# A change to a kernel

A Trainium2 kernel in Tile. Each change is traced through the code before it is run; then its result is given, and at the end why.

## The inputs

From the reference program:

~~~python
D_MODEL = 1024
BATCH = 1
SEQ = 256
DEPTH = 2
GRID_W = 64
CTX_LEN = 256
N_MIXERS = 2
HEAD_DIM = 64
N_HEADS = D_MODEL // HEAD_DIM
DECAY_LORA = 64
AAA_LORA = 64
GATE_LORA = 128
CONV_W = 3
N_EXPERTS = 16
N_GROUPS = 4
EXPERTS_PER_GROUP = N_EXPERTS // N_GROUPS
TOP_K = 2
EXPERT_DIM = 512
N_RWKV = (DEPTH + N_MIXERS - 1) // N_MIXERS
N_SCONV = DEPTH // N_MIXERS
RMS_EPS = 1e-6
GN_EPS = 64e-5
L2_EPS = 1e-12
kernel_name = 'hybrid_rwkv7_shortconv_grouped_moe_prefix_dit'
_drawn_inputs = setup_inputs
def setup_inputs(seed: int = 0) -> dict:
    key = jax.random.key(seed)
    ks = iter(jax.random.split(key, 48))
    def nrm(shape, scale):
        return scale * jax.random.normal(next(ks), shape, jnp.float32)
    def uni(shape, lo, hi):
        return jax.random.uniform(next(ks), shape, jnp.float32, lo, hi)
    d, na, nb = D_MODEL, N_RWKV, N_SCONV
    inv = d ** -0.5
    return {
        'x': nrm((BATCH, SEQ, d), 1.0),
        'c': nrm((BATCH, d), 1.0),
        'ctx': nrm((BATCH, CTX_LEN, d), 1.0),
        'c_ctx': nrm((d,), 1.0),
        'ada_w': nrm((DEPTH, d, 6 * d), 0.5 * inv),
        'ada_b': nrm((DEPTH, 6 * d), 0.01),
        'norm_g': 1.0 + nrm((DEPTH, 2, d), 0.02),
        'rw_mu': uni((na, 6, d), 0.0, 1.0),
        'rw_w_rkv': nrm((na, 3, d, d), inv),
        'rw_w0': uni((na, 2, d), -6.0, -1.0),
        'rw_w1': nrm((na, 2, d, DECAY_LORA), inv),
        'rw_w2': nrm((na, 2, DECAY_LORA, d), 0.1 * DECAY_LORA ** -0.5),
        'rw_a0': nrm((na, 2, d), 0.1),
        'rw_a1': nrm((na, 2, d, AAA_LORA), inv),
        'rw_a2': nrm((na, 2, AAA_LORA, d), 0.5 * AAA_LORA ** -0.5),
        'rw_g1': nrm((na, d, GATE_LORA), inv),
        'rw_g2': nrm((na, GATE_LORA, d), GATE_LORA ** -0.5),
        'rw_k_k': 0.85 + nrm((na, d), 0.05),
        'rw_k_a': 1.0 + nrm((na, d), 0.05),
        'rw_r_k': nrm((na, N_HEADS, HEAD_DIM), 0.1),
        'rw_gn_w': 1.0 + nrm((na, d), 0.02),
        'rw_gn_b': nrm((na, d), 0.01),
        'rw_w_o': nrm((na, d, d), inv),
        'sc_w_in': nrm((nb, d, 3 * d), inv),
        'sc_conv': nrm((nb, CONV_W, d), CONV_W ** -0.5),
        'sc_w_out': nrm((nb, d, d), inv),
        'router_w': nrm((d, N_EXPERTS), inv),
        'router_b': nrm((N_EXPERTS,), 0.01),
        'moe_w_gate': nrm((DEPTH, N_EXPERTS, d, EXPERT_DIM), inv),
        'moe_w_up': nrm((DEPTH, N_EXPERTS, d, EXPERT_DIM), inv),
        'moe_w_down': nrm((DEPTH, N_EXPERTS, EXPERT_DIM, d), EXPERT_DIM ** -0.5),
        'final_g': 1.0 + nrm((d,), 0.02),
    }
def setup_inputs(seed=0):
    import zlib
    import numpy as np
    out = dict(_drawn_inputs(seed))
    spreads = {}
    factors = {'rw_w1': 8.0,
     'rw_w2': 4.591,
     'rw_r_k': 3.033,
     'rw_gn_w': 11.347,
     'rw_gn_b': 40.907,
     'final_g': 23.84}
    for name, (base, spread) in spreads.items():
        noise = np.random.default_rng([zlib.crc32(name.encode()), seed]).standard_normal(out[name].shape)
        drawn = base * np.exp(spread * noise) if base else spread * noise
        out[name] = __import__('jax').numpy.asarray(drawn.astype(out[name].dtype))
    for name, factor in factors.items():
        out[name] = (out[name] * factor).astype(out[name].dtype)
    return out
~~~

## The kernel

This version passes the check below. Parts that the changes do not touch are left out, as marked.

~~~python
# ... lines 1 to 3 stand in the diff
import concourse.tile as tile
from concourse import mybir
F32 = mybir.dt.float32
F32R = mybir.dt.float32r
AF = mybir.ActivationFunctionType
ALU = mybir.AluOpType
AX = mybir.AxisListType
PSUM = bass.MemoryType.PSUM
DRAM = bass.MemoryType.DRAM
D = 1024
T = 256
TC = 256
TT = T + TC
P = 128
NB = D // P
CH = 64
NCH = TT // CH
E = 16
FE = 512
# ... lines 23 to 28 stand in the diff
       ("rb", 16)]
VO = {}
NV = 0
# ... lines 32 to 40 stand in the diff
    CO[_n] = NC
    NC += _w
def _constants():
    c = np.zeros((P, NC), np.float32)
    p = np.arange(P)
    r = p % 64
    def put(name, a):
        a = np.broadcast_to(np.asarray(a, np.float32).reshape(a.shape[0], -1), (P, dict(_CN)[name]))
        c[:, CO[name]:CO[name] + a.shape[1]] = a
    s = np.arange(64)
    one = np.ones((P, 64))
# ... lines 52 to 59 stand in the diff
                           np.concatenate([one, r[:, None] >= s[None]], 1)], 1))
    put("hsel", np.stack([p < 64, p >= 64], 1))
    put("sel", np.stack([p % 32 == 0, p % 32 == 1], 1))
    put("one2", np.ones((P, 2)))
    put("ones", np.ones((P, P)))
    put("tri", p[:, None] < p[None])
    put("iota", np.broadcast_to(p[None], (P, P)))
    put("gidx", np.broadcast_to(4.0 - np.tile(np.arange(4), 2)[None], (P, 8)))
    put("eidx", np.broadcast_to(16.0 - np.tile(np.arange(16), 2)[None], (P, 32)))
    return c
class Kern:
    def __init__(self, tc, nc, io):
        self.tc, self.nc, self.io = tc, nc, io
    def split(self, hi, lo, src):
        self.nc.scalar.copy(hi, src)
        self.nc.vector.tensor_sub(lo, src, hi.bitcast(F32))
    def mm3(self, out, lhs, rhs, start, stop):
        mm = self.nc.tensor.matmul
        mm(out, lhs[0], rhs[0], start=start, stop=False)
        mm(out, lhs[0], rhs[1], start=False, stop=False)
        mm(out, lhs[1], rhs[0], start=False, stop=stop)
    def v(self, name, i=0, n=1):
        return self.vec[:, VO[name] + i:VO[name] + i + n]
    def k(self, name, a=0, b=None):
        w = dict(_CN)[name]
        t, o = (self.cst, 0) if CO[name] < NC1 else (self.cst2, NC1)
        return t[:, CO[name] - o + a:CO[name] - o + (w if b is None else b)]
# ... lines 87 to 89 left out
        ring = self.ring if self.nw % (nb + ne) < nb else self.extra
# ... lines 91 to 99 left out
    def ada(self, l, cg):
# ... lines 101 to 113 left out
        nc.vector.tensor_add(self.mod[l][:, cg * 4:cg * 4 + 4, :],
                             p2[:, 0:8].rearrange("p (q n) -> p q n", n=2),
                             self.v("ada_b", l * 48 + cg * 4, 4).unsqueeze(2).broadcast_to([P, 4, 2]))
    def rms_scale(self, dst, src, n, pool, psum):
# ... lines 118 to 120 left out
        for fb in range(NB):
# ... lines 122 to 133 left out
        for t in range(nt):
            nc.tensor.transpose(pb[:, t * P:t * P + P], rs[:, 2 * t:2 * t + 1].broadcast_to([P, P]), self.k("ident"))
        for fb in range(NB):
# ... lines 137 to 143 left out
    def setup(self, es):
# ... lines 145 to 147 left out
        self.ring = es.enter_context(tc.tile_pool(name="ring", bufs=2))
# ... lines 149 to 152 left out
        self.cst = keep.tile([P, NC1], F32, name="cst")
        nc.scalar.dma_start(self.cst, io["cst"][:, :NC1])
# ... lines 155 to 163 left out
    def rwkv_proj(self):
        tc, nc, io = self.tc, self.nc, self.io
        with ExitStack() as es:
# ... lines 167 to 169 left out
            tmp = es.enter_context(tc.tile_pool(name="p1tmp", bufs=2))
# ... lines 171 to 174 left out
            x = xsp.tile([P, NB, TT], F32, tag="xs", name="x")
# ... lines 176 to 178 left out
            xn = big.tile([P, NB, TT], F32, name="xn")
            xx = big.tile([P, NB, TT], F32, name="xx")
            self.rms_scale(x, x, TT, tmp, ps)
            al, bl = self.mod_cols(0, 0, 0, 0, "l0")
            ac, bc = self.mod_cols(0, 0, 0, 1, "c0")
            for fb in range(NB):
# ... lines 185 to 188 left out
                for lo, hi, w in ((0, TC, TC), (TC, TT, 64)):
# ... lines 190 to 196 left out
            def mixed(which, n):
                lo = TT - n
                hi_t = xsp.tile([P, NB, n], F32R, tag="xs", name=f"xh{which}")
                lo_t = xsp.tile([P, NB, n], F32R, tag="xs", name=f"xl{which}")
                for fb in range(NB):
                    t = tmp.tile([P, TT], F32, tag="mix", name="mix")[:, :n]
# ... lines 203 to 213 left out
            def defer(*gens):
                for g in list(pend):
                    if next(g, 0) == 0:
                        pend.remove(g)
                for g in gens:
                    if next(g, 0) != 0:
                        pend.append(g)
            def proj_fm(which, wi, n, done):
                xh, xl = mixed(which, n)
                for half in range(2):
                    for q in range(2):
                        wh, wl = wsplit(self.wpiece(io["rk"][wi, half][:, 2048 * q:2048 * q + 2048]))
                        wh = wh.rearrange("p (f k m) -> p f k m", f=2, k=NB)
                        wl = wl.rearrange("p (f k m) -> p f k m", f=2, k=NB)
                        for f in range(2):
                            fb = half * 4 + q * 2 + f
# ... lines 230 to 234 left out
            def k_done(fb, pt):
                kt = tmp.tile([P, TT], F32, tag="ko", name="ko", bufs=3)
                nc.vector.tensor_copy(kt, pt)
                nc.scalar.dma_start(self.k_d[fb], kt)
                sq = tmp.tile([P, TT], F32, tag="mix", name="ksq")
                nc.scalar.activation(sq, pt, AF.Square, scale=self.v("k_k", fb))
                yield 1
# ... lines 242 to 250 left out
                nc.scalar.copy(rx, rn.unsqueeze(2).broadcast_to([P, 8, 64]))
                yield 1
                rb = ps2.tile([P, 512], F32, tag="n", name="rnps")
                for t in range(4):
                    nc.tensor.transpose(rb[:, t * P:t * P + P],
                                        rx[:, 2 * t:2 * t + 2, :].rearrange("p a b -> p (a b)"), self.k("ident"))
                kk = tmp.tile([P, TT], F32, tag="kko", name="kko")
                nc.vector.scalar_tensor_tensor(kk, kt, self.v("k_k", fb), rb, op0=ALU.mult, op1=ALU.mult)
                nc.scalar.dma_start(self.kk_d[fb], kk)
            def r_done(fb, pt):
                rt = tmp.tile([P, TT], F32, tag="ro", name="ro")[:, :T]
                nc.vector.tensor_copy(rt, pt)
                nc.scalar.dma_start(self.r_d[fb], rt)
                yield 1
            proj_fm(1, 1, TT, k_done)
            w1 = tmp.tile([P, NB, 3, P], F32, tag="lora1", name="lora1", bufs=1)
            nc.scalar.dma_start(w1, io["lora1"])
            for which, j in ((3, 0), (4, 1), (5, 2)):
                n = TT if j < 2 else T
# ... lines 270 to 281 left out
            proj_fm(0, 0, T, r_done)
            xh, xl = mixed(2, TT)
            for half in range(2):
                for q in range(2):
                    wh, wl = wsplit(self.wpiece(io["wv"][half][:, 2048 * q:2048 * q + 2048]))
                    wh = wh.rearrange("p (k m) -> p k m", k=NB)
                    wl = wl.rearrange("p (k m) -> p k m", k=NB)
                    for tt in range(4):
# ... lines 290 to 294 left out
                        vt = tmp.tile([P, 256], F32, tag="vo", name="vo")
                        nc.vector.tensor_copy(vt, pt)
                        o = half * 512 + q * 256
                        nc.scalar.dma_start(self.v_d[tt * P:tt * P + P, o:o + 256], vt)
    def rwkv_wkv(self, todo):
        tc, nc, io = self.tc, self.nc, self.io
        with ExitStack() as es:
            st = es.enter_context(tc.tile_pool(name="p2st", bufs=1))
            two = es.enter_context(tc.tile_pool(name="p2two", bufs=2))
            four = es.enter_context(tc.tile_pool(name="p2four", bufs=4))
            el = es.enter_context(tc.tile_pool(name="p2el", bufs=1))
            self.ps_ada = pp = es.enter_context(tc.tile_pool(name="p2pp", bufs=2, space=PSUM))
            pq_ = es.enter_context(tc.tile_pool(name="p2pq", bufs=4, space=PSUM))
# ... lines 308 to 313 left out
            al_bd = static([P, NCH, P], "al_bd")
            be_bd = static([P, NCH, P], "be_bd")
            ka_bd = static([P, NCH, P], "ka_bd")
            d_bd = static([P, NCH, P], "d_bd")
            ao_bd = static([P, NCH, P], "ao_bd")
            b_bd = [static([P, NCH, P], f"b_bd{i}") for i in range(4)]
            v_bd = [static([P, NCH, P], f"v_bd{i}") for i in range(2)]
            at_bd = [static([P, NCH, P], f"at_bd{i}", None) for i in range(4)]
            s_bd = [[static([P, P], f"s_bd{d}{i}") for i in range(2)] for d in range(2)]
            peb = [static([P, NCH, 65], f"peb{d}", 1.0) for d in range(2)]
            a_d = static([P, 32, 32], "a_d")
            a_l = static([P, 32, 32], "a_l", None)
            t_l = static([P, 16, 32], "t_l", None)
            t_d = static([P, 32, 16], "t_d", None)
            rst = static([P, NCH, 64], "rst", 1.0)
            nc.gpsimd.memset(rst[:, :, 0:1], 0.0)
            kah = st.tile([P, NB], F32, name="kah")
            kai = st.tile([P, NB], F32, name="kai")
            nc.vector.tensor_scalar_mul(kah, self.v("k_a", 0, 8), 0.5)
            nc.vector.tensor_scalar(kai, kah, -1.0, 1.0, op0=ALU.mult, op1=ALU.add)
            wah = st.tile([P, 32], F32, name="wah")
            nc.vector.tensor_scalar_mul(wah, self.v("w0", 0, 32), 0.5)
            def halves(fn):
                for h in range(2):
                    fn(h, slice(64 * h, 64 * h + 64))
            def c64(t):
                return t.rearrange("p (c t) -> p c t", t=64)
            def pcopy(out, in_):
                nc.gpsimd.tensor_scalar_mul(out, in_, 1.0)
            class Pair:
                pass
            def load(fb):
                q = Pair()
                q.fb = fb
                q.fs = fs = slice(fb * P, fb * P + P)
                q.kt = two.tile([P, TT], F32, tag="kt", name="kt", bufs=1)
# ... lines 350 to 388 stand in the diff
                pe = peb[d]
                incl = pe[:, :, 0:64] if d else pe[:, :, 1:65]
                excl = pe[:, :, 1:65] if d else pe[:, :, 0:64]
                tot = pe[:, :, 0:1] if d else pe[:, :, 64:65]
                nc.scalar.activation(incl, ls, AF.Exp, scale=-0.5 * CDEC)
                ex = ls
                nc.scalar.activation(ex, ls, AF.Exp, scale=0.5 * CDEC)
                kd = el.tile([P, TT], F32, tag="kd", name="kd")
                nc.vector.tensor_scalar(kd, at, kah[:, fb:fb + 1], kai[:, fb:fb + 1], op0=ALU.mult, op1=ALU.add)
                nc.vector.tensor_mul(kd, kd, q.kt)
                if d == 0:
                    pcopy(q.kdsum, kd[:, TC:])
                else:
                    nc.gpsimd.tensor_add(q.kdsum, q.kdsum, kd[:, TC:])
                    nc.vector.scalar_tensor_tensor(q.kdsum, q.kdsum, self.v("r_k", fb), q.rt,
                                                   op0=ALU.mult, op1=ALU.mult)
                yield
                halves(lambda h, hs: nc.gpsimd.tensor_mul(al_bd[hs, :, 64 * h:64 * h + 64][:, :, ::o],
                                                          c64(q.kk)[hs], excl[hs]))
                q.bk = bk = el.tile([P, NCH, 2, 64], F32, tag="bk", name="bk")
                nc.vector.scalar_tensor_tensor(at, at, 1.0, q.kk, op0=ALU.add, op1=ALU.mult)
                nc.vector.scalar_tensor_tensor(bk[:, :, 0, ::o], c64(at), 0.5, ex, op0=ALU.mult, op1=ALU.mult)
# ... lines 411 to 418 stand in the diff
                nc.vector.tensor_mul(rdl[:, :, 64:], c64(q.rt), incl[:, 4:8])
                q.rd[d] = [rdc, rdl]
                yield
# ... lines 422 to 429 stand in the diff
                    cs = slice(4 * g, 4 * g + 4)
                    pab = pq_.tile([P, 4, P], F32, tag="q", name="pab")
                    for j in range(4):
                        nc.tensor.matmul(pab[:, j], al_bd[:, 4 * g + j],
                                         q.bk[:, 4 * g + j].rearrange("p a t -> p (a t)"), start=True, stop=True)
                    nc.scalar.copy(q.apl[:, d, cs, :], pab[:, :, 0:64])
                    halves(lambda h, hs: nc.vector.tensor_mul(q.b[d][hs, cs, hs], pab[hs, :, 64:], mb[hs]))
                    yield
                    pat = pq_.tile([P, 4, P], F32, tag="q", name="pat")
                    for j in range(4):
                        nc.tensor.transpose(pat[:, j], al_bd[:, 4 * g + j], self.k("ident"))
                    nc.scalar.copy(q.at[d][:, cs], pat)
                    yield
                    for dst, stat, mk in ((q.gq[d][g], be_bd, "maskg"), (q.hk[d][g], ka_bd, "maskh")):
                        pq = pq_.tile([P, 4, P], F32, tag="q", name="pq")[:, :, :w]
                        for j in range(4):
                            nc.tensor.matmul(pq[:, j], stat[:, 4 * g + j], q.rd[d][g][:, j], start=True, stop=True)
                        mq = self.k(mk, P * d, P * d + w).unsqueeze(1).broadcast_to([P, 4, w])
                        if g == 0:
                            nc.scalar.copy(dst, pq)
                        else:
                            nc.vector.tensor_mul(dst, pq, mq)
                        yield
            def inverse(q):
                for b in range(4):
                    qs = slice(32 * b, 32 * b + 32)
                    cs = slice(32 * (b % 2), 32 * (b % 2) + 32)
# ... lines 457 to 463 stand in the diff
                    m, n = kk // 2 + 1, 31 - kk
                    u = el.tile([P, 144], F32, tag="lv", name="lv")
                    u = u[:, :m * n].rearrange("p (c i) -> p c i", i=n)
                    nc.vector.tensor_mul(u, a_l[:, kk:kk + 1, kk + 1:].broadcast_to([P, m, n]),
                                         t_l[:, 0:m, kk:kk + 1].broadcast_to([P, m, n]))
                    nc.vector.tensor_sub(t_l[:, 0:m, kk + 1:], t_l[:, 0:m, kk + 1:], u)
                    yield
                nc.vector.transpose(out=t_d.rearrange("p u j -> p j u"), in_=t_l)
                yield
            def solve(q, d):
                for b in range(4):
                    qs = slice(32 * b, 32 * b + 32)
                    nc.scalar.copy(d_bd[qs, :, qs].rearrange("p c (m a) -> p c m a", a=2),
                                   t_d.rearrange("p (a u) m -> p u m a", a=2)[qs, 8 * d:8 * d + 8])
                for h in range(2):
                    hs = slice(64 * h + 32, 64 * h + 64)
                    nc.vector.tensor_copy(ao_bd[hs, :, 64 * h:64 * h + 32], q.apl[hs, d, :, 0:32])
                def product(g, stat, rhs):
                    w = 64 if g == 0 else P
                    pq = pq_.tile([P, 4, P], F32, tag="q", name="pq")[:, :, :w]
                    for j in range(4):
                        nc.tensor.matmul(pq[:, j], stat[:, 4 * g + j], rhs[:, j], start=True, stop=True)
                    return pq
# ... lines 487 to 498 stand in the diff
                    nc.vector.tensor_sub(y0[g], y0[g], product(g, d_bd, u[g]))
                    yield
                for g in range(2):
                    nc.vector.tensor_sub(q.rd[d][g], q.rd[d][g], product(g, q.at[d], y0[g]))
                    yield
                    nc.vector.tensor_sub(q.hk[d][g], q.hk[d][g], product(g, q.b[d], y0[g]))
                    yield
            def chain(q):
                q.yt = yt = two.tile([P, 2, P], F32, tag="yt", name="yt")
                po = [[None] * NCH for _ in range(2)]
                def where(i, d):
                    return i // 4, (3 - i % 4 if d else i % 4)
                def hpart(i, d):
                    g, j = where(i, d)
                    m = 64 if g == 0 else P
                    po[d][i] = pc.tile([P, 512], F32, tag="pc", name="po")[:m, :P]
                    nc.tensor.matmul(po[d][i], q.hk[d][g][:, j], q.vbd[:, 4 * g + j], start=True, stop=i == 0)
                for i in range(NCH):
                    for d in range(2):
                        g, j = where(i, d)
                        hpart(i, d)
                        p = po[d][i]
                        if i > 0:
                            nc.tensor.matmul(p, q.rd[d][g][:, j], s_bd[d][i % 2], start=False, stop=True)
                        if i < NCH - 1:
                            sn = s_bd[d][(i + 1) % 2]
                            nc.vector.tensor_copy(sn[0:64, 0:64], p[0:64, 0:64])
                            nc.scalar.copy(sn[64:, 64:], p[0:64, 64:])
                        if g == 1:
                            y = yt[64 * (j % 2):64 * (j % 2) + 64, j // 2, :]
                            if i < 6:
                                nc.scalar.copy(y, p[64:, :])
                            else:
                                nc.vector.tensor_add(y, y, p[64:, :])
                        yield
            def finish(q):
                fb = q.fb
                pbn = pp.tile([P, 512], F32, tag="ada", name="pbn")
                for a in range(2):
                    nc.tensor.matmul(pbn[:, 2 * a:2 * a + 2], q.kdsum[:, a * P:a * P + P], self.k("hsel"),
                                     start=True, stop=True)
                bn = el.tile([P, 4], F32, tag="bn", name="bn")
                nc.vector.tensor_copy(bn, pbn[:, 0:4])
                y4 = q.yt.rearrange("p a (h v) -> p (a h) v", h=2)
                bv = el.tile([P, 4, 64], F32, tag="bv", name="bv")
                nc.gpsimd.tensor_mul(bv, q.vt.rearrange("p a (h v) -> p (a h) v", h=2),
                                     bn.unsqueeze(2).broadcast_to([P, 4, 64]))
                yield
                nc.vector.tensor_add(y4, y4, bv)
                mean = el.tile([P, 4], F32, tag="mean", name="mean")
                nc.vector.tensor_reduce(mean, y4, axis=AX.X, op=ALU.add)
                nc.vector.tensor_scalar_mul(mean, mean, 1.0 / 64)
                nc.vector.tensor_sub(y4, y4, mean.unsqueeze(2).broadcast_to([P, 4, 64]))
                nc.vector.tensor_mul(bv, y4, y4)
                nc.vector.tensor_reduce(mean, bv, axis=AX.X, op=ALU.add)
                nc.scalar.activation(mean, mean, AF.Sqrt, bias=self.eps_gn, scale=1.0 / 64)
                nc.vector.reciprocal(mean, mean)
                nc.vector.tensor_mul(y4, y4, mean.unsqueeze(2).broadcast_to([P, 4, 64]))
                yield
                pyt = pp.tile([P, 512], F32, tag="ada", name="pyt")
                for a in range(2):
                    nc.tensor.transpose(pyt[:, a * P:a * P + P], q.yt[:, a, :], self.k("ident"))
                pg = pp.tile([P, 512], F32, tag="ada", name="pg")
                nc.tensor.matmul(pg[:, :T], q.g2, self.sg, start=True, stop=True)
                yg = self.yg[:, fb, :]
                nc.vector.tensor_scalar(yg, pyt[:, :T], self.v("gn_w", fb), self.v("gn_b", fb),
                                        op0=ALU.mult, op1=ALU.add)
                nc.vector.tensor_mul(yg, yg, pg[:, :T])
                yield
            def adas(n):
                for _ in range(n):
                    if todo:
                        self.ada(*todo.pop(0))
                        yield
            def seq(*gens):
                for g in gens:
                    yield from g
            def late(n, gen):
                for _ in range(n):
                    yield
                yield from gen
            def drive(*gw):
                gens = [[g, w, 0.0] for g, w in gw if g is not None]
                while gens:
                    x = min(gens, key=lambda x: x[2])
                    try:
                        next(x[0])
                        x[2] += 1.0 / x[1]
                    except StopIteration:
                        gens.remove(x)
            def front(q):
# ... lines 590 to 615 stand in the diff
            assert not todo
    def dense(self, tiles, act, pool, psum, done, base=0):
        for half, src in enumerate(tiles):
            for q in range(2):
                w = self.wpiece(src[:, 2048 * q:2048 * q + 2048])
                h = pool.tile([P, 2, NB, P], F32R, tag="wh", name="wh")
                l = pool.tile([P, 2, NB, P], F32R, tag="wl", name="wl")
                self.split(h, l, w.rearrange("p (f k m) -> p f k m", f=2, k=NB))
                for f in range(2):
                    fo = half * 4 + q * 2 + f
                    pt = psum.tile([P, 512], F32, tag="proj", name="dps")[:, :T]
                    for kc in range(NB):
                        self.mm3(pt, (h[:, f, kc], l[:, f, kc]), (act[0][:, kc], act[1][:, kc]),
                                 kc == 0, kc == NB - 1)
                    done(fo, pt)
    def residual(self, l, which, fb, h, pt):
        self.nc.vector.scalar_tensor_tensor(h[:, fb, :], pt, self.mod[l][:, which * 8 + fb, 0:1], h[:, fb, :],
                                            op0=ALU.mult, op1=ALU.add)
    def run(self, stop=None):
        tc, nc, io = self.tc, self.nc, self.io
        with ExitStack() as es:
            self.setup(es)
            dr = es.enter_context(tc.tile_pool(name="dr", bufs=1, space=DRAM))
            self.k_d = dr.tile([NB, P, TT], F32, name="k_d")
            self.kk_d = dr.tile([NB, P, TT], F32, name="kk_d")
            self.r_d = dr.tile([NB, P, T], F32, name="r_d")
            self.v_d = dr.tile([TT, D], F32, name="v_d")
            h = self.keep.tile([P, NB, T], F32, name="h")
            with ExitStack() as e2:
                mid = e2.enter_context(tc.tile_pool(name="mid", bufs=1))
                self.tw = mid.tile([P, TT], F32, name="tw")
                self.ta = mid.tile([P, TT], F32, name="ta")
                self.sg = mid.tile([P, T], F32, name="sg")
# ... lines 649 to 652 left out
                with ExitStack() as e3:
# ... lines 654 to 656 left out
                    yh = pool.tile([P, NB, T], F32R, name="yh", bufs=1)
                    yl = pool.tile([P, NB, T], F32R, name="yl", bufs=1)
# ... lines 659 to 666 left out
            self.cst2 = self.keep.tile([P, NC - NC1], F32, name="cst2")
            nc.scalar.dma_start(self.cst2, io["cst"][:, NC1:])
# ... lines 669 to 679 left out
            with ExitStack() as e4:
                pool = e4.enter_context(tc.tile_pool(name="fin", bufs=2))
                psum = e4.enter_context(tc.tile_pool(name="finps", bufs=2, space=PSUM))
                hn = pool.tile([P, NB, T], F32, name="hn", bufs=1)
                self.rms_scale(hn, h, T, pool, psum)
# ... lines 685 to 687 left out
    def conv(self, h):
        tc, nc, io = self.tc, self.nc, self.io
        with ExitStack() as es:
# ... lines 691 to 694 left out
            xn = one.tile([P, NB, T], F32, name="xn1")
            xh = one.tile([P, NB, T], F32R, name="xh1")
            xl = one.tile([P, NB, T], F32R, name="xl1")
            u = one.tile([P, NB, T], F32, name="u1")
            oh = one.tile([P, NB, T], F32R, name="oh1")
            ol = one.tile([P, NB, T], F32R, name="ol1")
            self.rms_scale(xn, h, T, pool, psum)
# ... lines 702 to 710 left out
            def b_done(fo, pt):
                c = pool.tile([P, T], F32, tag="mix", name="cvo")
# ... lines 713 to 727 left out
    def route(self, h2, pool, psum):
# ... lines 729 to 739 left out
        nc.vector.tensor_add(sel.rearrange("p (t e) -> p t e", t=2), s.rearrange("p (t e) -> p t e", t=2),
                             self.v("rb", 0, 16).unsqueeze(1).broadcast_to([P, 2, 16]))
# ... lines 742 to 749 left out
        def first_max(oh, val, n, idx, tag):
# ... lines 751 to 754 left out
            nc.vector.tensor_tensor(out=o3, in0=v3, in1=m.unsqueeze(2).broadcast_to([P, 2, n]), op=ALU.is_equal)
            nc.vector.tensor_mul(oh, oh, idx)
            nc.vector.tensor_reduce(m, o3, axis=AX.X, op=ALU.max)
            nc.vector.tensor_tensor(out=o3, in0=idx.rearrange("p (t n) -> p t n", n=n),
                                    in1=m.unsqueeze(2).broadcast_to([P, 2, n]), op=ALU.is_equal)
        gh = tl(8, "r_gh")
        first_max(gh, gs, 4, self.k("gidx"), "g")
        ghb = gh.unsqueeze(2).broadcast_to([P, 8, 4])
# ... lines 763 to 766 left out
        nc.vector.tensor_add(selm.rearrange("p (g e) -> p g e", e=4), selm.rearrange("p (g e) -> p g e", e=4),
                             low[:, 0:8].unsqueeze(2).broadcast_to([P, 8, 4]))
# ... lines 769 to 781 left out
        nc.vector.tensor_mul(c3, c3, den.unsqueeze(2).broadcast_to([P, 2, 16]))
# ... lines 783 to 796 left out
    def moe(self, l, h):
        tc, nc, io = self.tc, self.nc, self.io
        with ExitStack() as es:
# ... lines 800 to 804 left out
            with ExitStack() as e2:
                pre = e2.enter_context(tc.tile_pool(name="mop", bufs=2))
                pps = e2.enter_context(tc.tile_pool(name="mopps", bufs=2, space=PSUM))
                h2 = pre.tile([P, NB, T], F32, name="h2", bufs=1)
                self.rms_scale(h2, h, T, pre, pps)
# ... lines 810 to 814 left out
                for t in range(2):
                    for q in range(2):
                        pt = pps.tile([P, 512], F32, tag="m", name="h2tp")
                        for i in range(4):
                            nc.tensor.transpose(pt[:, i * P:i * P + P], h2[:, q * 4 + i, t * P:t * P + P],
                                                self.k("ident"))
# ... lines 821 to 823 left out
            acc = psa.tile([P, NB, T], F32, name="acc")
            ws = es.enter_context(tc.tile_pool(name="mows", bufs=4))
# ... lines 826 to 836 left out
            def gates(g, i, e):
                pt = ps.tile([P, 512], F32, tag="m", name="gps")
                for t in range(2):
                    nc.tensor.transpose(pt[:, t * P:t * P + P], g[:, t, i].bitcast(F32), self.k("ident"))
                st = pool.tile([P, T], F32R, tag="st", name="st")
                nc.scalar.copy(st, pt[:, :T])
                for t in range(2):
                    nc.tensor.matmul(pt[:, T:T + 1], g[:, t, i].bitcast(F32), cmb[:, t * E + e:t * E + e + 1],
                                     start=t == 0, stop=t == 1)
                gw = pool.tile([P, 1], F32, tag="gw", name="gw")
                nc.vector.tensor_copy(gw, pt[:, T:T + 1])
# ... lines 848 to 868 left out
            def wparts(w):
                wh = ws.tile([P, 2, 512], F32R, tag="wh", name="wh")
                wl = ws.tile([P, 2, 512], F32R, tag="wl", name="wl")
# ... lines 872 to 893 left out
            def down(e, sg, gw, st):
                pt = ps.tile([P, 4, P], F32, tag="m", name="hetp")
                for k in range(4):
                    nc.tensor.transpose(pt[:, k], sg[:, k * P:k * P + P], self.k("ident"))
# ... lines 898 to 915 left out
            prev = mid = None
            for e in range(E + 2):
                nxt = None
                if e < E:
                    cur = gx
                    nxt = up(e, *cur)
                if e % 2 == 1 and e + 1 < E:
                    gx = gather(e + 1)
                if prev is not None:
                    scatter(*prev, e - 2 == 0, e - 2 == E - 1)
                    prev = None
                if mid is not None:
                    prev = down(e - 1, *mid)
                mid = nxt
            over = nc.values_load(cnti[0:1, 0:1], min_val=0, max_val=T,
                                  skip_runtime_bounds_check_because="a count of the T tokens")
            with tc.If(over > P):
                for e in range(E):
# ... lines 934 to 957 left out
                    for k in range(4):
                        nc.tensor.transpose(pt[:, k], sg[:, k * P:k * P + P], self.k("ident"))
# ... lines 960 to 973 left out
def host_inputs(inp):
    f = {k: np.asarray(v, np.float32) if np.asarray(v).dtype != np.float32 else np.asarray(v)
         for k, v in inp.items()}
    def blocks(w, nf):
        kc, m = w.shape[0] // P, w.shape[1]
        return np.ascontiguousarray(
            w.reshape(kc, P, m // (nf * P), nf, P).transpose(2, 1, 3, 0, 4)).reshape(m // (nf * P), P, -1)
    def moving(w, n):
        kc, m = w.shape[0] // P, w.shape[1]
        return np.ascontiguousarray(w.reshape(kc, P, m // n, n).transpose(2, 1, 0, 3)).reshape(m // n, P, -1)
    a = {}
    a["x"] = np.ascontiguousarray(np.concatenate([f["ctx"][0], f["x"][0]], 0).T.reshape(NB, P, TT)
# ... lines 986 to 989 left out
    vec = np.concatenate([z.reshape(-1, P).T for z in cols]
                         + [np.broadcast_to(f["router_b"][None], (P, E))], 1)
    a["vec"] = np.ascontiguousarray(vec)
    a["cst"] = _constants()
    a["ada"] = np.stack([moving(f["ada_w"][l], 512) for l in range(2)])
    a["lora1"] = np.ascontiguousarray(
        np.concatenate([f["rw_w1"][0][0], f["rw_w1"][0][1], f["rw_a1"][0][0], f["rw_a1"][0][1], f["rw_g1"][0]], 1)
        .reshape(NB, P, 3 * P).transpose(1, 0, 2)).reshape(P, -1)
    def second(w, d):
        z = np.zeros((P, D), np.float32)
        z[64 * d:64 * d + 64] = w[d]
        return z
    l2 = np.stack([second(f["rw_w2"][0], 0), second(f["rw_w2"][0], 1), second(f["rw_a2"][0], 0),
                   second(f["rw_a2"][0], 1), f["rw_g2"][0]], 1)
    a["lora2"] = np.ascontiguousarray(l2.reshape(P, 5, NB, P).transpose(2, 0, 1, 3)).reshape(NB, P, -1)
    a["rk"] = np.stack([blocks(f["rw_w_rkv"][0][i], 4) for i in range(2)])
    wv = f["rw_w_rkv"][0][2]
    a["wv"] = np.ascontiguousarray(wv.reshape(NB, P, 2, 2, 256).transpose(2, 1, 3, 0, 4)).reshape(2, P, -1)
    a["router"] = np.ascontiguousarray(f["router_w"].reshape(NB, P, E).transpose(1, 0, 2)).reshape(P, -1)
    a["sc_in"] = blocks(f["sc_w_in"][0], 4)
    a["sc_out"] = blocks(f["sc_w_out"][0], 4)
    for n, m in (("wg", "moe_w_gate"), ("wu", "moe_w_up"), ("wd", "moe_w_down")):
        w = f[m]
        kc, nh = w.shape[2] // P, w.shape[3] // 512
        a[n] = np.ascontiguousarray(w.reshape(2, E, kc, P, nh, 512).transpose(0, 1, 3, 4, 2, 5)).reshape(2, E, P, -1)
# ... lines 1015 to 1018 left out
def kernel(**inputs):
    import concourse.bacc as bacc
    from concourse.bass_utils import run_bass_kernel_spmd
# ... lines 1022 to 1027 left out
    io["out"] = nc.dram_tensor("out_0", (P, NB * T), F32, kind="ExternalOutput").ap()
# ... lines 1029 to 1031 left out
    o = np.asarray(r.results[0]["out_0"]).reshape(P, NB, T)
    return np.ascontiguousarray(o.transpose(2, 1, 0)).reshape(1, T, D)
~~~

## The check

Each version is built for the chip and then run in the instruction-level simulator with its race detector on. The run must end, and the outputs must be finite and agree with the reference within bounds. A version can fail by a data race, a semaphore race, a deadlock, NaN or inf, wrong values, a read of memory that it has not written, or a refusal by the build. The simulator fills memory that was never written with NaN and refuses most reads of bytes that still belong to an earlier tile. Tile gives a tile its slot at its first write; tiles of one tag take their slots in the order in which the code first writes them, while other ready work may be reordered; a deadlock over slots is found when the kernel is built.

## Change 1, to the kernel above

~~~diff
--- before.py
+++ after.py
@@ -1,3 +1,4 @@
+import itertools
 from contextlib import ExitStack
 import numpy as np
 import concourse.bass as bass
@@ -23,6 +24,7 @@
 EPS_RMS = 1e-6
 EPS_GN = 64e-5
 EPS_L2 = 1e-24
+SPLIT = 14
 CDEC = float(np.exp(-0.5))
 _VN = [("c", 8), ("c_ctx", 8), ("ada_b", 96), ("norm_g", 32), ("mu", 48), ("w0", 16), ("a0", 16),
        ("k_k", 8), ("k_a", 8), ("r_k", 8), ("gn_w", 8), ("gn_b", 8), ("conv", 24), ("final_g", 8),
@@ -32,9 +34,9 @@
 for _n, _w in _VN:
     VO[_n] = NV
     NV += _w
-_CN = [("ident", 128), ("i2", 64), ("maskb", 128), ("unit", 512), ("maskg", 256), ("maskh", 256),
+_CN = [("ident", 128), ("i2", 64), ("maskb", 128), ("unit", 2), ("maskg", 256), ("maskh", 256),
        ("hsel", 2), ("sel", 2), ("one2", 2), ("ones", 128), ("tri", 128), ("iota", 128), ("gidx", 8), ("eidx", 32)]
-NC1 = 128 + 64 + 128 + 512 + 256 + 256 + 2 + 2 + 2
+NC1 = 128 + 64 + 128 + 2 + 256 + 256 + 2 + 2 + 2
 CO = {}
 NC = 0
 for _n, _w in _CN:
@@ -52,8 +54,7 @@
     put("ident", np.eye(P))
     put("i2", r[:, None] == s[None])
     put("maskb", np.stack([s[None] < r[:, None], s[None] > 63 - r[:, None]], 1))
-    m = np.arange(16)
-    put("unit", (s[None, None, :32] == 2 * m[None, :, None] + (p % 32 // 16)[:, None, None]))
+    put("unit", np.stack([p % 32 < 16, p % 32 >= 16], 1))
     put("maskg", np.stack([np.concatenate([one, r[:, None] <= s[None]], 1),
                            np.concatenate([one, 63 - r[:, None] >= s[None]], 1)], 1))
     put("maskh", np.stack([np.concatenate([one, r[:, None] <= s[None]], 1),
@@ -350,39 +351,39 @@
                 nc.sync.dma_start(q.kt, self.k_d[fb])
                 q.kk = two.tile([P, TT], F32, tag="kkh", name="kkh", bufs=1)
                 nc.sync.dma_start(q.kk, self.kk_d[fb])
-                q.l2 = two.tile([P, 4, P], F32, tag="l2", name="l2")
+                q.l2 = two.tile([P, 4, P], F32, tag="l2", name="l2", bufs=1)
                 nc.sync.dma_start(q.l2, io["lora2"][fb].rearrange("p (a b) -> p a b", b=P)[:, :4])
-                q.rt = two.tile([P, T], F32, tag="rt", name="rt")
+                q.rt = two.tile([P, T], F32, tag="rt", name="rt", bufs=1)
                 nc.sync.dma_start(q.rt, self.r_d[fb])
                 q.kdsum = two.tile([P, T], F32, tag="kdsum", name="kdsum", bufs=3)
+                q.apl = two.tile([P, 2, NCH, 64], F32, tag="apl", name="apl")
+                q.b = [b_bd[2 * (fb % 2) + d] for d in range(2)]
+                q.at = [at_bd[2 * (fb % 2) + d] for d in range(2)]
                 q.rd, q.gq, q.hk = [None] * 2, [None] * 2, [None] * 2
                 return q
             def load_late(q):
                 fb, fs = q.fb, q.fs
-                q.vt = two.tile([P, 2, P], F32, tag="vt", name="vt", bufs=3)
+                q.vt = two.tile([P, 2, P], F32, tag="vt", name="vt", bufs=2)
                 nc.sync.dma_start(q.vt, self.v_d[TC:TT, fs].rearrange("(a p) f -> p a f", p=P))
-                q.g2 = two.tile([P, P], F32, tag="g2", name="g2", bufs=3)
+                q.g2 = two.tile([P, P], F32, tag="g2", name="g2", bufs=2)
                 nc.sync.dma_start(q.g2, io["lora2"][fb][:, 4 * P:])
                 q.vbd = v_bd[fb % 2]
                 halves(lambda h, hs: nc.sync.dma_start(
                     q.vbd[hs, :, hs], self.v_d[:, fb * P + 64 * h:fb * P + 64 * h + 64]
                     .rearrange("(c s) f -> s c f", s=64)))
-                q.apl = two.tile([P, 2, NCH, 64], F32, tag="apl", name="apl", bufs=1)
-                q.b = [b_bd[2 * (fb % 2) + d] for d in range(2)]
-                q.at = [at_bd[2 * (fb % 2) + d] for d in range(2)]
             def elementwise(q, d):
                 fb, o = q.fb, -1 if d else 1
                 wp = pp.tile([P, 512], F32, tag="ada", name="wp")
                 nc.tensor.matmul(wp, q.l2[:, d, :], self.tw, start=True, stop=True)
                 ap_ = pp.tile([P, 512], F32, tag="ada", name="ap_")
                 nc.tensor.matmul(ap_, q.l2[:, 2 + d, :], self.ta, start=True, stop=True)
-                yield
                 ws = el.tile([P, TT], F32, tag="ws", name="ws")
                 nc.scalar.activation(ws, wp, AF.Tanh, bias=wah[:, 8 * d + fb:8 * d + fb + 1], scale=0.5)
                 at = el.tile([P, TT], F32, tag="at", name="at")
                 nc.scalar.activation(at, ap_, AF.Tanh, bias=wah[:, 16 + 8 * d + fb:16 + 8 * d + fb + 1], scale=0.5)
+                yield
                 nc.vector.tensor_scalar_add(ws, ws, 1.0)
-                ls = el.tile([P, NCH, 64], F32, tag="ls", name="ls")
+                ls = c64(el.tile([P, TT], F32, tag="ls", name="ls"))
                 nc.vector.tensor_tensor_scan(out=ls.rearrange("p c t -> p (c t)")[:, ::o],
                                              data0=rst.rearrange("p c t -> p (c t)"), data1=ws[:, ::o],
                                              initial=0.0, op0=ALU.mult, op1=ALU.add)
@@ -411,8 +412,8 @@
                 nc.vector.tensor_mul(bk[:, :, 1, :], c64(kd), ex)
                 halves(lambda h, hs: nc.scalar.copy(be_bd[hs, :, hs], bk[hs, :, 0, :]))
                 halves(lambda h, hs: nc.vector.tensor_copy(ka_bd[hs, :, hs], bk[hs, :, 1, :]))
-                rdc = four.tile([P, 4, 64], F32, tag="rdc", name="rdc", bufs=5)
-                rdl = four.tile([P, 4, P], F32, tag="rdl", name="rdl", bufs=5)
+                rdc = four.tile([P, 4, 64], F32, tag="rdc", name="rdc", bufs=6)
+                rdl = four.tile([P, 4, P], F32, tag="rdl", name="rdl", bufs=6)
                 i2b = self.k("i2").unsqueeze(1).broadcast_to([P, 4, 64])
                 nc.gpsimd.tensor_mul(rdc, i2b, tot[:, 0:4].broadcast_to([P, 4, 64]))
                 nc.gpsimd.tensor_mul(rdl[:, :, 0:64], i2b, tot[:, 4:8].broadcast_to([P, 4, 64]))
@@ -422,8 +423,8 @@
             def pre(q, d):
                 q.gq[d] = [four.tile([P, 4, 64], F32, tag="gqc", name="gqc"),
                            four.tile([P, 4, P], F32, tag="gql", name="gql")]
-                q.hk[d] = [four.tile([P, 4, 64], F32, tag="hkc", name="hkc"),
-                           four.tile([P, 4, P], F32, tag="hkl", name="hkl")]
+                q.hk[d] = [four.tile([P, 4, 64], F32, tag="hkc", name="hkc", bufs=6),
+                           four.tile([P, 4, P], F32, tag="hkl", name="hkl", bufs=6)]
                 mb = self.k("maskb", 64 * d, 64 * d + 64).unsqueeze(1).broadcast_to([P, 4, 64])
                 for g in range(2):
                     w = 64 if g == 0 else P
@@ -457,7 +458,10 @@
                     nc.scalar.copy(a_d.rearrange("p (a u) j -> p a u j", a=2)[qs],
                                    q.apl.rearrange("p d c t -> p (d c) t")[qs, :, cs].unsqueeze(1)
                                    .broadcast_to([32, 2, 16, 32]))
-                nc.gpsimd.tensor_scalar_mul(t_l, self.k("unit").rearrange("p (m r) -> p m r", r=32), 1.0)
+                nc.gpsimd.memset(t_l, 0.0)
+                for a in range(2):
+                    pcopy(t_l.rearrange("p m r -> p (m r)")[:, a:a + 511:34],
+                          self.k("unit", a, a + 1).broadcast_to([P, 16]))
                 nc.vector.transpose(out=a_l, in_=a_d.rearrange("p u j -> p j u"))
                 yield
                 for kk in range(31):
@@ -487,12 +491,14 @@
                 y0, u = [None] * 2, [None] * 2
                 for g in range(2):
                     w = 64 if g == 0 else P
-                    y0[g] = el.tile([P, 4, w], F32, tag=f"y0{g}", name="y0")
+                    y0[g] = el.tile([P, TT], F32, tag=("kd", "ws")[g], name="y0")[:, :4 * w] \
+                        .rearrange("p (j w) -> p j w", w=w)
                     nc.scalar.copy(y0[g], product(g, d_bd, q.gq[d][g]))
                     yield
                 for g in range(2):
                     w = 64 if g == 0 else P
-                    u[g] = el.tile([P, 4, w], F32, tag=f"u{g}", name="u")
+                    u[g] = el.tile([P, TT], F32, tag=("ls", "at")[g], name="u")[:, :4 * w] \
+                        .rearrange("p (j w) -> p j w", w=w)
                     nc.scalar.copy(u[g], product(g, ao_bd, y0[g]))
                     yield
                 for g in range(2):
@@ -590,26 +596,27 @@
                 yield from pre(q, 0)
                 yield from elementwise(q, 1)
                 yield from pre(q, 1)
+            def every(q):
+                yield from elementwise(q, 0)
+                yield from front(q)
             cur = load(0)
+            for _ in every(cur):
+                pass
             load_late(cur)
-            for _ in elementwise(cur, 0):
-                pass
-            for _ in seq(front(cur), inverse(cur)):
-                pass
+            inv = inverse(cur)
+            next(inv)
             nxt = load(1)
-            for _ in elementwise(nxt, 0):
-                pass
+            drive((inv, 32), (every(nxt), 21))
             prev = None
             for fb in range(NB):
+                inv = late(0, inverse(nxt)) if nxt else iter(())
+                half = itertools.islice(inv, SPLIT)
+                drive((seq(solve(cur, 0), solve(cur, 1)), 20), (half, SPLIT),
+                      (finish(prev) if prev else None, 3), (adas(1), 1))
                 if nxt:
                     load_late(nxt)
-                back = seq(solve(cur, 0), solve(cur, 1))
-                drive((back, 20), (front(nxt) if nxt else None, 19), (late(6, finish(prev)) if prev else None, 10))
                 nn = load(fb + 2) if fb + 2 < NB else None
-                ahead = elementwise(nn, 0) if nn else None
-                if ahead:
-                    next(ahead)
-                drive((chain(cur), 16), (inverse(nxt) if nxt else None, 33), (ahead, 2), (adas(3), 3))
+                drive((chain(cur), 16), (inv, 33 - SPLIT), (every(nn) if nn else None, 21), (adas(2), 2))
                 prev, cur, nxt = cur, nxt, nn
             for _ in finish(prev):
                 pass
~~~

### Trace

1. The diff in order, without judgement.
   - `itertools` is imported and `SPLIT = 14` added.
   - Constant `unit` goes from 512 to 2 columns, with `NC1` and its `put` changed.
   - `l2` and `rt` get bufs=1. `apl`, `q.b` and `q.at` move from `load_late` to `load`, and `apl` goes from bufs 1 to the pool's 2.
   - `vt` and `g2` go from 3 to 2.
   - In `elementwise` the first yield moves behind the two Tanh, and `ls` becomes a flat tile seen through `c64`.
   - `rdc` and `rdl` go from 5 to 6, `hkc` and `hkl` from 4 to 6.
   - `t_l` is set by a memset and two strided copies.
   - `y0` and `u` use tags `kd`, `ws`, `ls`, `at`.
   - The driver is reordered: `every`, a split inverse, `finish(prev)` beside `solve`, `adas(1)` plus `adas(2)`.

2. Constants. `NC1` = 128+64+128+2+256+256+2+2+2 = 840, and the widths before "ones" sum to 840. So `CO["ones"]` = 840 is not below `NC1` and goes to `cst2`; "one2" at 838 stays in `cst`. The `put` gives (128, 2), which broadcasts to (P, 2). The bookkeeping agrees.

3. Does the new `t_l` equal the old? Old: 1 where r = 2m + (p%32//16), flat index 32m + r = 34m + a. New: `[:, a:a + 511:34]`. For a=0 the indices are 0, 34, ..., 510, sixteen of them. For a=1 they are 1, ..., 511, sixteen again, with stop 512 inside the row. Column 0 of `unit` is 1 for p%32 < 16, column 1 for the rest. Partition 5 gets ones at 34m and zeros at 34m+1; partition 20 the reverse. Source [P,1] broadcast to [P,16] matches the output. Both are SBUF, so GpSimd may do them. The memset and the copies overlap in bytes, and Tile tracks that write-after-write. Same values.

4. `t_l`, `a_l`, `a_d`, `t_d` have one copy each. Could the early `inverse(nxt)` spoil `t_d` while `solve(cur)` reads it? `inverse` yields 1 + 31 + 1 = 33 times, and `t_d` is written just before yield 33. `islice(inv, 14)` hands out 14 values and does not advance the generator for a fifteenth, so it stops after kk=12. The first drive ends only once both solves end. The second drive resumes at kk=13 and writes `t_d` then, behind all `d_bd` copies. `t_l` and `a_l` of cur were last read before that inverse ended, one drive earlier. For fb=0, `next(inv)` and the drive with weight 32 finish inverse(0) before `solve`. For fb=7 `nxt` is None, `inv` is `iter(())`, and both drives drop it at once. Closed on every trip.

5. Names set before use. `every(cur)` runs before `load_late(cur)`. `elementwise` reads `l2`, `kt`, `kk`, `rt`, `kdsum`; `pre` reads `apl`, `b`, `at`, all now set in `load`. `vbd` is first read in `chain`, `vt` and `g2` in `finish`, after `load_late`. On trip fb, `load_late(nxt)` precedes the trip in which `chain(nxt)` runs. Nothing is read unset.

6. Is a parity buffer overwritten while live? At fb=0 `every(nn)` with nn=2 writes `b_bd[0..1]` and `at_bd[0..1]`, cur's own. Their readers are the `product` calls in `solve(cur)`, all issued in the preceding drive; `chain` reads `hk`, `rd`, `vbd`, `s_bd`. Tile makes the write wait for those matmuls. `v_bd[1]` is loaded for pair 1 during fb=0; at fb=1 `v_bd[0]` is reloaded for pair 2 after chain(0) is emitted. Safe.

7. Slots, counted in the second drive with cur, nxt, nn alive.
   - `rdc`, `rdl`, `hkc`, `hkl`: two per pair, three pairs, 6. Fits, with no wait on the chain running beside it.
   - `gqc`, `gql`: cur's were last read in `solve(cur)`, so nxt and nn need 4 of 4.
   - `apl`: cur's last read is the `ao_bd` copy; nxt and nn need 2 of 2.
   - `kdsum`: cur, nxt, nn, 3 of 3, prev's being read by `finish(prev)` one drive before.
   - `vt`, `g2`: cur and nxt, 2 of 2; `load_late(nxt)` stands after `finish(prev)`.
   - `yt`: `chain(cur)` writes after `finish(prev)`, within 2.
   - `kt`, `kkh`, `l2`, `rt`: one slot; `load(fb + 2)` comes after `every(nxt)` was exhausted in the previous trip.
   No first write waits on a reader issued later.

8. Do the shared `el` tags cycle? `kd`, `ws`, `ls`, `at` are used by `elementwise` and `solve`, each with one slot. The first drive holds solve, inverse, finish, adas; the second holds chain, inverse, every, adas. So the two users never interleave. Inside `solve`, `y0[0]` takes `kd`, `y0[1]` `ws`, `u[0]` `ls`, `u[1]` `at`, four distinct slots. `solve(cur, 1)` follows through `seq` once every read of the d=0 tiles is emitted. Inverse uses `lv`, finish `bn`, `bv`, `mean`. No cycle.

9. Shapes of these views. [P, 512] cut to 4*64 = 256 or 4*128 = 512 columns and split (j, w) gives [P,4,w], as `product` and the subtractions expect. The unwritten half of the `kd` tile for g=0 is never read. `ls` through `c64` merges back to 512 contiguous columns for the scan. Legal and fully written.

10. PSUM. With the yield moved, `wp` and `ap_` fill the two "ada" slots and both readers follow at once; `finish` and each ada step also issue their readers before yielding, as far as printed (ada's middle is left out and unchanged). `product` and `pre` consume each `q` tile before a yield. Pool sizes are unchanged. No slot is held across a turn.

11. `adas`: old 3 per trip, new 1 + 2, so 24 at most both times; `assert not todo` meets the same count.

12. SBUF bytes per partition. Down: cst 2040, l2 2048, rt 1024, vt 1024, g2 512, the y0/u tags 6144, total 12792. Up: apl 4096, rdc 1024, rdl 2048, hkc 2048, hkl 4096, total 13312. Net +520 bytes. Pools in left-out lines keep the total from being formed; this stays a small open risk.

13. Weighing. No fault emerges. The riskiest new access is the early inverse beside `solve(cur)`, closed by `itertools.islice(inv, SPLIT)`, which stops 19 yields before the `t_d` write; next is the tag sharing, closed by the separate drives. A pass is expected, with residual doubt on the 520 bytes.

Verdict before the run: it passes the check (chance of passing: 88 in 100).

### Result

The version passed the check.

## Why change 1 passed

A near version deadlocked:

~~~text
DeadlockException: Deadlock detected!
Tile g2_3154 (needed by I-3155, InstDMACopy from kernel.py::369) is waiting for a slot of tag 'g2' (without tag= or offset=, a tile's tag is its name) of pool 'p2two' (bufs=2); all of that tag's slots are held by g2_2046, g2_2549.
Tile apl_2059 (needed by I-2121, InstTensorCopy from kernel.py::436) is waiting for a slot of tag 'apl' (without tag= or offset=, a tile's tag is its name) of pool 'p2two' (bufs=1); all of that tag's slots are held by apl_1866.
[cut]
~~~

From that version to this one (the hunks that bear on the fault; 2 others are left out):

~~~diff
--- before.py
+++ after.py
@@ -357,5 +357,5 @@
                 nc.sync.dma_start(q.rt, self.r_d[fb])
                 q.kdsum = two.tile([P, T], F32, tag="kdsum", name="kdsum", bufs=3)
-                q.apl = two.tile([P, 2, NCH, 64], F32, tag="apl", name="apl", bufs=1)
+                q.apl = two.tile([P, 2, NCH, 64], F32, tag="apl", name="apl")
                 q.b = [b_bd[2 * (fb % 2) + d] for d in range(2)]
                 q.at = [at_bd[2 * (fb % 2) + d] for d in range(2)]
@@ -492,10 +492,12 @@
                 for g in range(2):
                     w = 64 if g == 0 else P
-                    y0[g] = el.tile([P, 4, w], F32, tag=f"y0{g}", name="y0")
+                    y0[g] = el.tile([P, TT], F32, tag=("kd", "ws")[g], name="y0")[:, :4 * w] \
+                        .rearrange("p (j w) -> p j w", w=w)
                     nc.scalar.copy(y0[g], product(g, d_bd, q.gq[d][g]))
                     yield
                 for g in range(2):
                     w = 64 if g == 0 else P
-                    u[g] = el.tile([P, 4, w], F32, tag=f"u{g}", name="u")
+                    u[g] = el.tile([P, TT], F32, tag=("ls", "at")[g], name="u")[:, :4 * w] \
+                        .rearrange("p (j w) -> p j w", w=w)
                     nc.scalar.copy(u[g], product(g, ao_bd, y0[g]))
                     yield
~~~

The easiest place to break was `apl`, whose tile for the next pair is written before the current pair has finished with its own. In the opening drive, `every(nxt)` reaches `nc.scalar.copy(q.apl[:, d, cs, :], pab[:, :, 0:64])` for pair 1. Pair 0's last reads are the `ao_bd` copies in `solve(cur, 0)` and `solve(cur, 1)`, written only in the later `fb` loop.

The near version had `bufs=1` there. Its message says `apl_2059`, needed by I-2121, waits while `apl_1866` holds the only slot. These are likely pair 1's and pair 0's tiles. The message does not print the rest of the cycle. Likely, the blocked copy keeps its PSUM tile and place in order, while the solve for d=1 can refill `ao_bd` only after the d=0 products, whose `q` tiles come later.

Dropping `bufs=1` gives the pool's 2. In each later second drive, cur's `apl` is already past `solve`, so only nxt and nn need slots. The `g2` line is likely a consequence: the passing version also has `bufs=2` for `g2`, with `load_late(nxt)` after `finish(prev)`.

The `y0`/`u` tag sharing frees 6144 bytes, which more than covers the 4096 of the second `apl` slot. The deciding slot rule comes from the message and the code. The near version yields no program for a chip.

The trace in hindsight. Step 7 decided it: `apl` needs two live tiles and has two slots, and every other count in that step recounts correctly. It works out the loop's second drive; the opening drive, where the near version most likely stuck, is covered only by its general closing sentence, yet two pairs and two slots hold there too. Recounted: `NC1` 840, 33 inverse yields with 14 taken, and 12792 bytes down against 13312 up, net 520. The pass settles the space doubt of step 12 for the build. Step 10 rested partly on the left-out middle of `ada`.

To carry over. When a software pipeline starts a later pair's work sooner, count for each tag the pairs still alive at that tile's first write, the opening drive included, and where they exceed the slots check that the slot's release does not depend on a reader written afterwards that itself waits behind the blocked write.
